# Conditioned two-layer transformer trunk with top-64 indexed attention and squared-ReLU MLPs

A Trainium2 kernel in Tile, and a series of changes to it. Each change is traced through the code, then its result is given.

Most weights arrive by DMA into `raw` tiles, and `split` divides each into a float32r high part and a remainder under the tags `whi` and `wlo`, four slots each, so that two or three matmuls per product keep most of the float32 precision. A start phase sums the modulation columns in 33 steps and projects the normalised input; the first attention then runs eight groups of four heads through `a_project`, `a_attend` and `a_out`, and the MLPs and a second attention follow. PSUM is eight single-slot bank tags that `bank` hands out in rings, and SBUF intermediates share the `slot` tags of `arena`. `filler` threads the remaining modulation sums between these units. The kernel writes no semaphore: the order comes from tracked reads and writes of tiles and from the release of their slots.

## The inputs

The reference program's inputs, by name, type and shape:

~~~text
x: float32 [1, 256, 2048]
c: float32 [1, 2048]
rel_bias: float32 [32, 32]
ada_w: float32 [2, 2048, 12288]
ada_b: float32 [2, 12288]
norm_g: float32 [2, 4, 2048]
a_w_in: float32 [1, 2048, 912]
a_q_norm: float32 [1, 512]
a_kv_norm: float32 [1, 256]
a_idx_k_norm: float32 [1, 128]
a_w_qb: float32 [1, 512, 4096]
a_w_idx_qb: float32 [1, 512, 2048]
a_w_uk: float32 [1, 32, 256, 128]
a_w_uv: float32 [1, 32, 256, 128]
a_w_out: float32 [1, 4096, 2048]
b_w_in: float32 [1, 2048, 6144]
b_w_out: float32 [1, 2048, 2048]
mlp_w1: float32 [2, 2048, 8192]
mlp_w2: float32 [2, 8192, 2048]
~~~

## The kernel

This version passes the check below. Parts that the changes do not touch are left out, as marked.

~~~python
import math
from contextlib import ExitStack, contextmanager, nullcontext
import concourse.bass as bass
import concourse.tile as tile
from concourse import mybir
from concourse._compat import with_exitstack
from concourse.masks import make_identity
F32 = mybir.dt.float32
F32R = mybir.dt.float32r
BF16 = mybir.dt.bfloat16
AF = mybir.ActivationFunctionType
ALU = mybir.AluOpType
AX = mybir.AxisListType
P = 128
D = 2048
T = 256
NT = T // P
NC = D // P
FF = 4 * D
EPS = 1e-6
HA = 32
HB = 16
HI = 16
QR = 512
KVR = 256
TOPK = 64
WIN = QR + KVR + P + HI
BUCKETS = 32
BIG = 1e30
SENT = -3.0e38
BLK = 512
NB = D // BLK
AW = 1024
RAW = 4
ADA = 4
LEAD = 5
SEGS = ((0, 4), (4, 4), (8, 4), (12, 2), (14, 2))
@with_exitstack
def trunk(ctx: ExitStack, tc: tile.TileContext, x, c, rel_bias, ada_w, ada_b, norm_g, a_w_in, a_q_norm,
# ... lines 40 to 42 left out
    const = ctx.enter_context(tc.tile_pool(name="const", bufs=1))
    wp = ctx.enter_context(tc.tile_pool(name="wp", bufs=1))
    work = ctx.enter_context(tc.tile_pool(name="work", bufs=2))
    small = ctx.enter_context(tc.tile_pool(name="small", bufs=4))
    dram = ctx.enter_context(tc.tile_pool(name="dram", bufs=1, space=bass.MemoryType.DRAM))
    def uid(prefix, _n=[0]):
        _n[0] += 1
        return f"{prefix}_{_n[0]}"
    ident = const.tile([P, P], F32, name="ident")
    make_identity(nc, ident)
    ones = const.tile([P, P], F32, name="ones")
    nc.vector.memset(ones, 1.0)
    ones_r = const.tile([P, P], F32R, name="ones_r")
    nc.scalar.activation(ones_r, ones, AF.Copy)
    neg_ones = const.tile([P, P], F32, name="neg_ones")
    nc.vector.memset(neg_ones, -1.0)
    neg_tri = const.tile([P, P], F32, name="neg_tri")
    nc.gpsimd.affine_select(out=neg_tri, in_=neg_ones, pattern=[[-1, P]], compare_op=ALU.is_ge,
                            fill=0.0, base=0, channel_multiplier=1)
    big_ident = const.tile([P, P], BF16, name="big_ident")
    nc.vector.tensor_scalar(big_ident, ident, BIG, None, op0=ALU.mult)
    flip = const.tile([P, P], F32, name="flip")
# ... lines 65 to 67 left out
    big_flip = const.tile([P, P], BF16, name="big_flip")
    nc.vector.tensor_scalar(big_flip, flip, BIG, None, op0=ALU.mult)
    ident_b = const.tile([P, P], BF16, name="ident_b")
    nc.vector.tensor_copy(ident_b, ident)
    strict = const.tile([P, P], BF16, name="strict")
# ... lines 73 to 75 left out
    mhalf = const.tile([P, NT], F32, name="mhalf")
    nc.vector.memset(mhalf, -0.5)
    xs = [[const.tile([P, BLK], F32, name=f"x_{t}_{j}") for j in range(NB)] for t in range(NT)]
    def raw_tile():
        return wp.tile([P, 1024], F32, tag="raw", name=uid("raw"), bufs=RAW)
    def part_tiles():
        return (wp.tile([P, 1024], F32R, tag="whi", name=uid("whi"), bufs=4),
                wp.tile([P, 1024], F32R, tag="wlo", name=uid("wlo"), bufs=4))
    def fetch(src, a, n):
        half = a // 2
        raws = [raw_tile() for _ in range(2)]
        for i, raw in enumerate(raws):
            nc.sync.dma_start(out=raw[:, :half * n].rearrange("p (a n) -> p a n", a=half),
                              in_=src[:, i * half:(i + 1) * half])
        return raws
    def halves(raws, a, n, into=None):
        res = []
        half = a // 2
        w = slice(0, half * n)
        for i, raw in enumerate(raws):
            hi, lo = into[i] if into else part_tiles()
            split(hi[:, w], lo[:, w], raw[:, w])
            for k in range(half):
                res.append((hi[:, k * n: (k + 1) * n], lo[:, k * n: (k + 1) * n]))
        return res
    def rows(w, k0, k1, c0, c1):
        return w.rearrange("(a p) n -> p a n", p=P)[:, k0:k1, c0:c1]
    def mm3(o, sh, sl, mh, ml, start, stop):
        nc.tensor.matmul(o, sh, mh, start=start, stop=False, skip_group_check=True)
        nc.tensor.matmul(o, sh, ml, start=False, stop=False, skip_group_check=True)
        nc.tensor.matmul(o, sl, mh, start=False, stop=stop, skip_group_check=True)
    def split(dst_hi, dst_lo, src):
        return (nc.scalar.activation(dst_hi, src, AF.Copy).ins,
                nc.vector.tensor_sub(dst_lo, src, dst_hi.bitcast(F32)).ins)
    def inv_rms(ss, n):
        w = ss.shape[-1]
        v = small.tile([P, w], F32, tag="v", name=uid("v"))
        nc.vector.tensor_scalar(v, ss, 1.0 / n, EPS, op0=ALU.mult, op1=ALU.add)
        r = small.tile([P, w], F32, tag="r", name=uid("r"))
        nc.gpsimd.tensor_tensor(r, v, mhalf[:, :w], op=ALU.pow)
        return r
    psum = ctx.enter_context(tc.tile_pool(name="psum", bufs=1, space=bass.MemoryType.PSUM))
    rings = {}
    def banks(**kinds):
        rings.clear()
        rings.update({kind: [list(b), 0] for kind, b in dict(kinds, h=(4, 5), x=(6, 7)).items()})
    def bank(kind, name):
        ring = rings[kind]
        ring[1] += 1
        return psum.tile([P, BLK], F32, tag=f"bank{ring[0][(ring[1] - 1) % len(ring[0])]}", name=uid(name))
    def small_ps(name, tag="s"):
        return bank(tag, name)
    banks(f=(0, 1), m=(2, 3), lg=(4, 5), s=(6,), av=(7,), col=(4, 5))
    crow = work.tile([16, P], F32, tag="rows", name="crow")
    nc.sync.dma_start(out=crow, in_=c.rearrange("o (a p) -> (o a) p", p=P))
    def columns(src_rows, n, name):
        p = small_ps(name)
        nc.tensor.transpose(p[:, :n], src_rows, ident[:n, :n])
        col = const.tile([P, n], F32, name=f"{name}_col")
        nc.vector.tensor_copy(col, p[:, :n])
        return col
    ccol = columns(crow, 16, "c")
    cs = const.tile([P, NC], F32, name="cs")
# ... lines 139 to 143 left out
    sp = sp_.enter_context(tc.tile_pool(name="start", bufs=1))
# ... lines 145 to 148 left out
    for i, (src, n, name) in enumerate(small_rows):
        r_ = sp.tile([P, P], F32, name=f"{name}_row")
        nc.scalar.dma_start(out=r_[:n], in_=src)
        small_rows[i] = (r_[:n], n, name)
    kvncol = const.tile([P, 2], F32, name="kvncol")
    nc.scalar.dma_start(out=kvncol, in_=a_kv_norm.rearrange("o (p k) -> p (o k)", k=2))
    ikncol = const.tile([P, 1], F32, name="ikncol")
    nc.scalar.dma_start(out=ikncol, in_=a_idx_k_norm.rearrange("o p -> p o"))
    rb = sp.tile([BUCKETS, HA], F32, name="rb")
    nc.gpsimd.dma_start(out=rb, in_=rel_bias)
    bk = sp.tile([BUCKETS, 3 * P], F32, name="bk")
    nc.gpsimd.dma_start(out=bk, in_=bucket)
    tab = sp.tile([HA, 3 * P], F32, name="tab")
    tab_d = dram.tile([HA, 3 * P], F32, name="tab_d")
    mods = {}
    gates = {}
    def add_row(acc, w, k, cs):
        if k == 0:
            nc.vector.tensor_scalar(acc, w, cs[:, 0:1], None, op0=ALU.mult)
        else:
            nc.vector.scalar_tensor_tensor(acc, w, cs[:, k:k + 1], acc, op0=ALU.mult, op1=ALU.add)
    def ada_columns(l, p, c0, acc, j):
        if (l, p) not in mods:
            mods[l, p] = const.tile([P, NC], F32, name=f"mod_{l}_{p}")
# ... lines 173 to 182 left out
    def gate_begin(l, p, c0):
        if c0 == 0:
            gates[l, p] = adap.tile([P, D], F32, tag="gg", name=f"gg_{l}_{p}", bufs=1)
            gi = 1 if p == 2 else 3
            nc.gpsimd.dma_start(out=gates[l, p], in_=norm_g[l, gi:gi + 1, :].to_broadcast([P, D]))
        b = work.tile([P, BLK], F32, tag="gb", name=uid("gb"), bufs=1)
        for j in range(2):
            nc.gpsimd.dma_start(out=b[32 * j:32 * j + 1], in_=ada_b[l:l + 1, p * D + c0 + j * BLK:
                                                                   p * D + c0 + (j + 1) * BLK])
        return b
    def gate_split(acc, j):
        both = work.tile([P, 2, T], F32R, tag="gb", name=uid("ahl"), bufs=1)
        split(both[:, 0], both[:, 1], acc[:, j * T:(j + 1) * T])
        return both
    def gate_end(l, p, c0, j, both):
        g = gates[l, p][:, c0 + j * T:c0 + (j + 1) * T]
        ps = small_ps("gate")[:, :T]
        nc.tensor.matmul(ps, ones_r, both[:, 0], start=True, stop=False)
        nc.tensor.matmul(ps, ones_r, both[:, 1], start=False, stop=True)
        nc.vector.tensor_mul(g, ps, g)
    class Filler:
        def __init__(self, parts):
            self.loads = [(l, p, half, k) for l, p in parts for half in range(D // AW) for k in range(NC)]
            self.steps = [(l, p, half, k) for l, p in parts for half in range(D // AW)
                          for k in range(NC + self.ends(p))]
            self.summed = 0
            self.ahead = [(l, p) for l, p in parts]
            self.loaded = []
            self.done = 0
            self.limit = 0
            self.per = self.due = 0.0
            self.acc = None
            self.held = False
        def load(self):
            l, p, half, k = self.loads[len(self.loaded)]
            w = adap.tile([P, AW], F32, tag="adaw", name=uid("adaw"), bufs=ADA)
            c0 = p * D + half * AW
            nc.sync.dma_start(out=w, in_=ada_w[l, k * P:(k + 1) * P, c0:c0 + AW])
            self.loaded.append(w)
        def set(self, parts, units, after=0):
            self.finish()
            for _ in range(parts):
                self.limit += D // AW * (NC + self.ends(self.ahead.pop(0)[1]))
            self.per = (self.limit - self.done) / units
            self.due = -self.per * after
        def step(self):
# ... lines 229 to 241 left out
            if k == 0:
                self.acc = adap.tile([P, AW], F32, tag="acc", name=uid("acc"), bufs=1)
# ... lines 244 to 255 left out
        def ends(p):
            return 4 if p in (2, 5) else 2
        def tick(self, weight=1):
            self.due += self.per * weight
            while self.due >= 1.0:
                self.due -= 1.0
                if self.done < self.limit:
                    self.step()
        def finish(self):
            while self.done < self.limit:
                self.step()
    filler = Filler([(0, 2), (0, 3), (0, 4), (0, 5), (1, 1), (1, 0), (1, 2), (1, 4), (1, 3), (1, 5)])
    prepared = []
    def prepare(src, a, n):
        prepared.append(unit(src, a, n))
    def unit(src, a, n, weight=1, into=None):
        if prepared:
            return prepared.pop()
        r = halves(fetch(src, a, n), a, n, into)
        filler.tick(weight)
        return r
    def s_piece(u, xk, nf, ps_tiles, n):
        for f in range(nf):
            o = ps_tiles[f // 2][:, (f % 2) * T:(f % 2 + 1) * T]
            fs = slice(f * P, (f + 1) * P)
            for k, hi, lo in u:
                xh, xl = xk(k)
                mm3(o, hi[:, fs], lo[:, fs], xh, xl, start=(k == 0 and f % 2 == 0), stop=(k == n - 1))
    def m_piece(u, xk, ps_tiles, n, tiles=range(NT)):
        for t in tiles:
            ts_ = slice(t * P, (t + 1) * P)
            o = ps_tiles[t]
            for k, hi, lo in u:
                xh, xl = xk(k)
                nc.tensor.matmul(o, xh[:, ts_], hi, start=(k == 0), stop=False)
                nc.tensor.matmul(o, xl[:, ts_], hi, start=False, stop=False)
                nc.tensor.matmul(o, xh[:, ts_], lo, start=False, stop=(k == n - 1))
    def out_part(w, k0, n, xk, yt, gate, ss, blocks, first, last, tags=("m",), early=None, ahead=None, hold=()):
        units, pt = {}, {}
        for d, tag in zip(blocks, tags):
            units[d] = []
            for u in range(0, n, 4):
                into = None
                if hold and d == blocks[0]:
                    held = [pair_tile(i, "w").rearrange("p a b t -> p (a b t)") for i in hold]
                    into = [held[:2], held[2:]]
                parts = unit(rows(w, k0 + u, k0 + u + 4, d * BLK, (d + 1) * BLK), 4, BLK, into=into)
                units[d].append([(u + i, hi, lo) for i, (hi, lo) in enumerate(parts)])
            pt[d] = [bank(tag, "m") for _ in range(NT)]
        if early:
            early()
        end = last and blocks[-1] == NB - 1
        if not end:
            for d in blocks:
                for u in units[d]:
                    m_piece(u, xk, pt[d], n)
        for t in range(NT):
            if end:
                for d in blocks:
                    m_piece(sum(units[d], []), xk, pt[d], n, (t,))
            for d in blocks:
                y = yt[t][d]
                if first:
                    nc.scalar.activation(y, pt[d][t], AF.Copy)
                else:
                    nc.vector.tensor_add(y, pt[d][t], y)
                if last:
                    sq = work.tile([P, BLK], F32, tag="sq", name=uid("sq"), bufs=1)
                    nc.scalar.activation(sq, y, AF.Square, accum_out=ss[t][:, d:d + 1])
            if end:
                s = small.tile([P, 1], F32, tag="s1", name=uid("s1"))
                nc.vector.reduce_sum(s, ss[t], axis=AX.X)
                r = inv_rms(s, D)
            if last:
                for d in blocks:
                    nc.vector.tensor_mul(yt[t][d], yt[t][d], gate[:, d * BLK:(d + 1) * BLK])
            if end:
                for j in range(NB):
                    nc.vector.scalar_tensor_tensor(xs[t][j], yt[t][j], r, xs[t][j], op0=ALU.mult, op1=ALU.add)
                if ahead:
                    xr[t] = norm(t)
                    ahead(t)
    def new_y(pool):
        yt = [[pool.tile([P, BLK], F32, tag="y", name=uid("y"), bufs=NT * NB) for _ in range(NB)] for _ in range(NT)]
        ss = [small.tile([P, NB], F32, tag="ss", name=uid("ss")) for _ in range(NT)]
        return yt, ss
    def norm(t):
        ss = small.tile([P, NB], F32, tag="ss2", name=uid("ss2"))
        for j in range(NB):
            sq = work.tile([P, BLK], F32, tag="sq", name=uid("sq"), bufs=1)
            nc.scalar.activation(sq, xs[t][j], AF.Square, accum_out=ss[:, j:j + 1])
        s = small.tile([P, 1], F32, tag="s1", name=uid("s1"))
        nc.vector.reduce_sum(s, ss, axis=AX.X)
        return inv_rms(s, D)
    def x_transposed(r, j, half, tag, xn):
        for t in range(NT):
            if half == 0:
                xn[t] = work.tile([P, BLK], F32, tag="xn", name=uid("xn"))
                nc.scalar.activation(xn[t], xs[t][j], AF.Copy, scale=r[t])
        ps = small_ps("hT", tag)
        for i in range(2):
            for t in range(NT):
                k = 2 * half + i
                nc.tensor.transpose(ps[:, i * T + t * P:i * T + (t + 1) * P], xn[t][:, k * P:(k + 1) * P], ident)
        return ps.rearrange("p (a t) -> p a t", a=2)
    def modulate(i, o, x_, a, b):
        if i % 2:
            return nc.scalar.activation(o, x_, AF.Identity, scale=a, bias=b)
        return nc.vector.tensor_scalar(o, x_, a, b, op0=ALU.mult, op1=ALU.add)
    xr, pace, first32 = {}, {"quiet": [None, None]}, {}
    def next_h(a, b):
        hts = [arena.tile([P, 4, 2, T], F32R, tag=f"h{j}", name=uid("h")) for j in range(4)]
        late32 = arena.tile([P, 2, 4, P], F32, tag="slot18", name=uid("late32"))
        def features(t, j):
            xn = work.tile([P, BLK], F32, tag="xn", name=uid("xn"))
            nc.scalar.activation(xn, xs[t][j], AF.Copy, scale=xr[t])
            ps = bank("h", "hT")
            for i in range(4):
                nc.tensor.transpose(ps[:, i * P:(i + 1) * P], xn[:, i * P:(i + 1) * P], ident)
            if t == 1 and j < 2:
                h32 = late32[:, j]
            else:
                h32 = work.tile([P, 4, P], F32, tag="h32", name=uid("h32"))
# ... lines 379 to 382 left out
            return h32
        def parts(t, j, h32):
            tsl = slice(t * P, (t + 1) * P)
            split(hts[j][:, :, 0, tsl], hts[j][:, :, 1, tsl], h32)
        def ahead(t):
            for j in range(2):
                first32[t, j] = features(t, j)
            if t == 1:
                pace["hold"] = list(pace["quiet"])
                filler.held = True
                for g in ((0, 0), (0, 1), (1, 0), (1, 1)):
                    parts(*g, first32[g])
                for g in ((0, 2), (0, 3), (1, 2), (1, 3)):
                    parts(*g, features(*g))
        return hts, ahead
    @contextmanager
    def quiet(what="hold"):
        with tc.issue_after(pace[what][0]), tc.issue_after(pace[what][1]):
            yield
    def pair_tile(i, name):
        return arena.tile([P, 2, 2, T], F32R, tag=f"slot{i}", name=uid(name))
    def first_units(src, slots):
        res = []
        for u in range(len(slots) // 2):
            for i in range(2):
                raw = arena.tile([P, 2, BLK], F32, tag=f"slot{slots[2 * u + i]}", name=uid("w"))
                nc.sync.dma_start(out=raw, in_=src(u)[:, 2 * i:2 * i + 2])
                res += [raw[:, 0], raw[:, 1]]
        return res
    def first_products(ps_tiles, ws):
        for t in range(NT):
            for k, w in enumerate(ws):
                nc.tensor.matmul(ps_tiles[t], first32[t, k // 4][:, k % 4], w, start=(k == 0), stop=False)
    def h_of(hts):
        return lambda k: (hts[k // 4][:, k % 4, 0, :], hts[k // 4][:, k % 4, 1, :])
    xT = sp.tile([P, NC, T], F32, name="xT")
    W2 = WIN - BLK
    pq = [bank("m", "pq") for _ in range(NT)]
    pk = [bank("f", "pk") for _ in range(NT)]
    mod = const.tile([P, 2, NC], F32, name="mod_start")
    mods[0, 0], mods[0, 1] = mod[:, 0], mod[:, 1]
    bcols, wa, acc, win, h32s = [], {}, {}, {}, {}
    steps = []
    for g, (_, n) in enumerate(SEGS):
        r = 8 // n
        rs = [r] * (NC // r) if g < len(SEGS) - 1 else [r] * (NC // r - 1) + [r // 2] * 2
        steps += [(g, sum(rs[:i]), r_) for i, r_ in enumerate(rs)]
    last_step = {g: i for i, (g, *_) in enumerate(steps)}
    def start_load(i):
        g, k, r = steps[i]
        k0, n = SEGS[g]
        w = sp.tile([P, 4 * BLK], F32, tag="w", name=uid("w"), bufs=LEAD + 1)
        wa[i] = w[:, :2 * r * n * P].rearrange("p (r a n) -> p r a n", r=r, a=2)
        for p in range(2):
            c0 = p * D + k0 * P
            nc.sync.dma_start(out=wa[i][:, :, p], in_=rows(ada_w[0], k, k + r, c0, c0 + n * P))
    def start_w_in(g):
        k0, n = SEGS[g]
        w = sp.tile([P, 4, WIN], F32, tag="win", name=uid("win"), bufs=2)
        nc.sync.dma_start(out=w[:, :n], in_=rows(a_w_in[0], k0, k0 + n, 0, WIN))
        win.update((k0 + i, w[:, i]) for i in range(n))
    def start_sum(i):
        g, k, r = steps[i]
        n = SEGS[g][1]
        on_pe = 1 if i == len(steps) - 1 else 0
        if k == 0:
            acc[g] = (sp.tile([P, 2 * BLK], F32, tag="acc", name=uid("acc"), bufs=2)[:, :2 * n * P],
                      bank("col", "col"))
        a_, ps = acc[g]
        for j in range(r - on_pe):
            add_row(a_, wa[i][:, j].rearrange("p a n -> p (a n)"), k + j, cs)
        last = i == last_step[g]
        for j in range(r - on_pe, r):
            for c_ in range(2 * n):
                nc.tensor.matmul(ps[:, c_:c_ + 1], wa[i][:, j, c_ // n, (c_ % n) * P:(c_ % n + 1) * P],
                                 cs[:, k + j:k + j + 1], start=(c_ == 0), stop=False,
                                 skip_group_check=True)
        if last:
            for c_ in range(2 * n):
                nc.tensor.matmul(ps[:, c_:c_ + 1], a_[:, c_ * P:(c_ + 1) * P], ones[:, 0:1],
                                 start=(on_pe == 0 and c_ == 0), stop=True, skip_group_check=True)
    def start_x():
        r = [norm(t) for t in range(NT)]
        xn = {}
        for j in range(NB):
            for half in range(2):
                ps = x_transposed(r, j, half, "av", xn)
                nc.scalar.activation(xT[:, 4 * j + 2 * half:4 * j + 2 * half + 2], ps, AF.Copy)
    def start_h(g):
        k0, n = SEGS[g]
        ks = slice(k0, k0 + n)
        b_ = bcols[0][:, :2 * NC].rearrange("p (a k) -> p a k", a=2)[:, :, ks]
        nc.vector.tensor_add(mod[:, :, ks], acc[g][1][:, :2 * n].rearrange("p (a k) -> p a k", a=2), b_)
        nc.vector.scalar_tensor_tensor(mod[:, 1, ks], mod[:, 1, ks], 1.0, gcol[:, ks], op0=ALU.add, op1=ALU.mult)
        h = sp.tile([P, 4, T], F32, tag="h", name=uid("h"), bufs=2)
        for i in range(n):
            k = k0 + i
            modulate(i if n == 2 else 1, h[:, i], xT[:, k], mod[:, 1, k:k + 1], mod[:, 0, k:k + 1])
            h32s[k] = h[:, i]
    def start_product(k, o, w_, c0, t):
        nc.tensor.matmul(o[t][:, :w_], h32s[k][:, t * P:(t + 1) * P], win[k][:, c0:c0 + w_],
                         start=(k == 0), stop=(k == NC - 1))
    outs = ((pq, BLK, 0), (pk, W2, BLK))
    waiting = []
    for i in range(len(steps) + LEAD):
        if i < len(steps):
            start_load(i)
            g, k, _ = steps[i]
            if k == 4:
                start_w_in(g)
        if i == 1:
            for t in range(NT):
                for j in range(NB):
                    nc.sync.dma_start(out=xs[t][j], in_=x[0, t * P:(t + 1) * P, j * BLK:(j + 1) * BLK])
        done = i - LEAD
        if done < 0:
            continue
        start_sum(done)
        g = steps[done][0]
        if done - 1 == last_step.get(g - 1):
            start_h(g - 1)
            waiting += range(SEGS[g - 1][0], sum(SEGS[g - 1]))
        for _ in range(1 if SEGS[g][1] == 4 else 2):
            if waiting:
                k = waiting.pop(0)
                for t in range(NT):
                    for o in outs:
                        start_product(k, *o, t)
        if done == 1:
# ... lines 512 to 514 left out
        if done == 9:
# ... lines 516 to 518 left out
            nc.gpsimd.dma_start(out=tab_d, in_=tab)
    start_h(len(SEGS) - 1)
    waiting += range(SEGS[-1][0], NC)
    for o in outs:
        for t in range(NT):
            for k in waiting:
                start_product(k, *o, t)
    qi_units = [halves(fetch(rows(a_w_idx_qb[0], 0, 4, u * BLK, (u + 1) * BLK), 4, BLK), 4, BLK) for u in range(2)]
    sp_.close()
    adap = ctx.enter_context(tc.tile_pool(name="adap", bufs=1, reuse_waits="tile"))
    ypool = ctx.enter_context(tc.tile_pool(name="ypool", bufs=1, reuse_waits="tile"))
    arena = ctx.enter_context(tc.tile_pool(name="arena", bufs=1, reuse_waits="tile"))
    filler.set(3, 60)
    qlat = arena.tile([P, 4, 2, T], F32R, tag="h0", name="qlat")
    q_tile, k_tile, v_tile = [arena.tile([P, 2, 2, BLK], F32, tag=f"h{j}", name=uid("qkv")) for j in range(1, 4)]
    ckv = pair_tile(8, "ckv")
    misc = arena.tile([P, 2 * BLK], F32, tag="slot9", name="misc")
    kidx, score = misc[:, :T], misc[:, T:T + 3 * P]
    mask, mask_t = [misc[:, i:i + 3 * P // 2].bitcast(BF16) for i in (T + 3 * P, 2 * BLK - 3 * P // 2)]
    lg_tile, pT_tile = [arena.tile([P, 2, BLK], F32, tag=f"slot{i}", name=uid("lg")) for i in (14, 15)]
    widx = const.tile([P, NT, HI], F32, name="widx")
    sums = [small.tile([P, NB], F32, tag="ss", name=uid("ss")) for _ in range(NT)]
    for t in range(NT):
        tsl = slice(t * P, (t + 1) * P)
        ss = sums[t]
        sq = work.tile([P, BLK], F32, tag="sq", name=uid("sq"), bufs=1)
        nc.scalar.activation(sq, pq[t], AF.Square, accum_out=ss[:, 0:1])
        r = inv_rms(ss[:, 0:1], QR)
        xn = work.tile([P, BLK], F32, tag="xn", name=uid("xn"))
        nc.scalar.activation(xn, pq[t], AF.Copy, scale=r)
        ps = small_ps("qT", "av")
        for i in range(4):
            nc.tensor.transpose(ps[:, i * P:(i + 1) * P], xn[:, i * P:(i + 1) * P], ident)
        h32 = work.tile([P, 4, P], F32, tag="h32", name=uid("h32"))
        nc.vector.tensor_mul(h32, ps.rearrange("p (a b) -> p a b", a=4), qncol.unsqueeze(2).to_broadcast([P, 4, P]))
        split(qlat[:, :, 0, tsl], qlat[:, :, 1, tsl], h32)
    for t in range(NT):
        tsl = slice(t * P, (t + 1) * P)
        ss = sums[t]
        sq = work.tile([P, BLK], F32, tag="sq", name=uid("sq"), bufs=1)
        nc.scalar.activation(sq[:, :KVR], pk[t][:, :KVR], AF.Square, accum_out=ss[:, 1:2])
        r = inv_rms(ss[:, 1:2], KVR)
        xn = work.tile([P, BLK], F32, tag="xn", name=uid("xn"))
        nc.scalar.activation(xn[:, :KVR], pk[t][:, :KVR], AF.Copy, scale=r)
        kx = xn[:, KVR:KVR + P]
        nc.scalar.activation(kx, pk[t][:, KVR:KVR + P], AF.Copy, accum_out=ss[:, 2:3])
        mean = small.tile([P, 1], F32, tag="mean", name=uid("mean"))
        nc.vector.tensor_scalar(mean, ss[:, 2:3], 1.0 / P, None, op0=ALU.mult)
        nc.vector.tensor_scalar(kx, kx, mean, None, op0=ALU.subtract)
        sq = work.tile([P, BLK], F32, tag="sq", name=uid("sq"), bufs=1)
        nc.scalar.activation(sq[:, :P], kx, AF.Square, accum_out=ss[:, 3:4])
        r = inv_rms(ss[:, 3:4], P)
        nc.vector.tensor_scalar(kx, kx, r, None, op0=ALU.mult)
        nc.vector.tensor_scalar(widx[:, t], pk[t][:, KVR + P:W2], HI ** -0.5 * P ** -0.5, None, op0=ALU.mult)
        ps = small_ps("kvT", "lg")
        for i in range(2):
            nc.tensor.matmul(ps[:, i * P:(i + 1) * P], xn[:, i:KVR:2], flip, start=True, stop=True)
        nc.tensor.transpose(ps[:, 2 * P:3 * P], kx, ident)
        h32 = work.tile([P, 4, P], F32, tag="h32", name=uid("h32"))
# ... lines 578 to 580 left out
        split(ckv[:, :, 0, rsl], ckv[:, :, 1, rsl], h32[:, :2])
        nc.vector.tensor_scalar(kidx[:, tsl], ps[:, 2 * P:3 * P], ikncol, None, op0=ALU.mult)
    q_of = lambda k: (qlat[:, k, 0, :], qlat[:, k, 1, :])
    kv_of = lambda k: (ckv[:, k, 0, :], ckv[:, k, 1, :])
    rng = ((slice(0, P), slice(0, P)), (slice(P, 3 * P), slice(0, 2 * P)))
    for u in range(4):
        if u < len(qi_units):
            parts = qi_units[u]
            filler.tick(1.5)
        else:
            parts = unit(rows(a_w_idx_qb[0], 0, 4, u * BLK, (u + 1) * BLK), 4, BLK, 1.5)
        pf = [bank("f", "qi") for _ in range(2)]
        s_piece([(k, hi, lo) for k, (hi, lo) in enumerate(parts)], q_of, 4, pf, 4)
        for a in range(2):
            qi = q_tile[:, u % 2, a].rearrange("p (a t) -> p a t", a=2)
            nc.scalar.activation(qi, pf[a].rearrange("p (a t) -> p a t", a=2), AF.Copy)
            for b in range(2):
                h = u * 4 + a * 2 + b
# ... lines 599 to 602 left out
                rl = work.tile([P, 3 * P], F32, tag="h32", name=uid("rl"))
                nc.scalar.activation(rl, ps[:, :3 * P], AF.Relu)
                for t in range(NT):
                    o = score[:, rng[t][0]]
                    wcol = widx[:, t, h:h + 1]
                    if h == 0:
                        nc.vector.tensor_scalar(o, rl[:, rng[t][0]], wcol, None, op0=ALU.mult)
                    else:
                        nc.vector.scalar_tensor_tensor(o, rl[:, rng[t][0]], wcol, o, op0=ALU.mult, op1=ALU.add)
    krng = ((slice(0, P), slice(P, 2 * P)), (slice(P, 3 * P), slice(0, 2 * P)))
    uk_src = a_w_uk[0].rearrange("h (p k) d -> p h (k d)", k=2)
    uv_src = a_w_uv[0].rearrange("h (p k) d -> p h (k d)", k=2)
    QS = P ** -0.5
    def a_project(hq):
        qparts = unit(rows(a_w_qb[0], 0, 4, hq * BLK, (hq + 1) * BLK), 4, BLK)
        khi, klo = a_kv_unit(uk_src, hq)
        vhi, vlo = a_kv_unit(uv_src, hq)
        qk = []
        for a in range(2):
            pf = bank("f", "pqT")
            s_piece([(k, hi[:, a * 2 * P:(a + 1) * 2 * P], lo[:, a * 2 * P:(a + 1) * 2 * P])
                     for k, (hi, lo) in enumerate(qparts)], q_of, 2, [pf], 4)
            qT = q_tile[:, hq % 2, a].rearrange("p (a t) -> p a t", a=2)
            nc.scalar.activation(qT, pf.rearrange("p (a t) -> p a t", a=2), AF.Copy, scale=QS)
            pf = bank("f", "pkT")
            for b in range(2):
                for k in range(2):
                    xh, xl = kv_of(k)
                    h = a * 2 + b
                    mm3(pf[:, b * T:(b + 1) * T], khi[:, h, k * P:(k + 1) * P], klo[:, h, k * P:(k + 1) * P],
                        xh, xl, start=(b == 0 and k == 0), stop=(k == 1))
            kT = k_tile[:, hq % 2, a].rearrange("p (a t) -> p a t", a=2)
            nc.scalar.activation(kT, pf.rearrange("p (a t) -> p a t", a=2), AF.Copy)
            qk.append((qT, kT))
        vt = []
        pv = [bank("m", "pv") for _ in range(NT)]
        vu = [(k, vhi[:, :, k * P:(k + 1) * P], vlo[:, :, k * P:(k + 1) * P]) for k in range(2)]
        m_piece(vu, kv_of, [p_.rearrange("p (h d) -> p h d", h=4) for p_ in pv], 2)
        for t in range(NT):
            v = v_tile[:, hq % 2, t]
            nc.scalar.activation(v, pv[t], AF.Copy)
            vt.append(v)
        return qk, vt
    biases, o_tile = {}, {}
    def a_attend(hq, hl, qk, vt):
        a, b = divmod(hl, 2)
        qT, kT = qk[a]
        if hl == 0:
            biases[0] = arena.tile([P, 2, 2, T], F32, tag=f"slot{12 + hq % 2}", name=uid("bias"))
        if b == 0:
            nc.gpsimd.dma_start(out=biases[0][:, a], in_=bass.AP(tensor=tab_d.tensor,
                                                                 offset=tab_d.offset + (4 * hq + hl) * 3 * P,
                                                                 ap=[[1, P], [3 * P, 2], [1, T]]))
            o_tile[0] = pair_tile((11, 16, 17, 18, 10)[(2 * hq + a) % 5], "o")
        bias = biases[0][:, a]
        ps = small_ps("lg", "lg")
        kw = dict(skip_group_check=True)
        for t in range(NT):
            f, ks = krng[t]
            nc.tensor.matmul(ps[:, f], qT[:, b, t * P:(t + 1) * P], kT[:, b, ks], start=(t == 0), stop=False, **kw)
        for i in range(3):
            f = slice(i * P, (i + 1) * P)
            nc.tensor.matmul(ps[:, f], mask_t[:, f], big_flip, start=False, stop=(i == 2), **kw)
        lg = lg_tile[:, hl % 2, :3 * P]
        st = small.tile([P, 6], F32, tag="st", name=uid("st"))
        for t in range(NT):
            f, _ = krng[t]
            nc.vector.tensor_tensor_reduce(lg[:, f], ps[:, f], bias[:, b, :(t + 1) * P], 1.0, -3.4e38,
                                           ALU.add, ALU.max, st[:, t:t + 1])
        nc.vector.tensor_scalar(st[:, 2:4], st[:, 0:2], -1.0, None, op0=ALU.mult)
        for t in range(NT):
            f, _ = krng[t]
            nc.scalar.activation(lg[:, f], lg[:, f], AF.Exp, bias=st[:, 2 + t:3 + t], accum_out=st[:, 4 + t:5 + t])
        rc = small.tile([P, 2], F32, tag="rc", name=uid("rc"))
        nc.vector.reciprocal(rc, st[:, 4:6])
        for t in range(NT):
            f, _ = krng[t]
            nc.scalar.activation(lg[:, f], lg[:, f], AF.Copy, scale=rc[:, t:t + 1])
        ps = small_ps("pT")
        for i, j in enumerate((0, 2, 1)):
            nc.tensor.transpose(ps[:, i * P:(i + 1) * P], lg[:, j * P:(j + 1) * P], ident)
        pT = pT_tile[:, hl % 2, :3 * P]
        nc.scalar.activation(pT, ps[:, :3 * P], AF.Copy)
        ps = small_ps("av", "av")
        hs = slice(hl * P, (hl + 1) * P)
        nc.tensor.matmul(ps[:, :T], vt[1][:, hs], pT[:, :T], start=True, stop=False, **kw)
        nc.tensor.matmul(ps[:, P:T], vt[0][:, hs], pT[:, T:], start=False, stop=True, **kw)
        o = o_tile[0][:, b]
        split(o[:, 0], o[:, 1], ps[:, :T])
        o_tiles[hq].append(o)
        filler.tick(0.33)
    def a_kv_unit(src, hq):
        raw = raw_tile()
        nc.sync.dma_start(out=raw.rearrange("p (h n) -> p h n", h=4), in_=src[:, 4 * hq:4 * hq + 4, :])
        hi, lo = part_tiles()
        split(hi, lo, raw)
        filler.tick(0.5)
        return hi.rearrange("p (h n) -> p h n", h=4), lo.rearrange("p (h n) -> p h n", h=4)
    def o_of(tiles):
        return lambda k: (tiles[k][:, 0], tiles[k][:, 1])
    projected = a_project(0)
    for s in (slice(0, P), slice(2 * P, 3 * P)):
        nc.gpsimd.affine_select(out=score[:, s], in_=score[:, s], pattern=[[-1, P]], compare_op=ALU.is_ge,
                                fill=SENT, base=0, channel_multiplier=1)
    for t in range(NT):
        o = score[:, rng[t][0]]
        for _ in range(TOPK // 8):
            m8 = small.tile([P, 8], F32, tag="m8", name=uid("m8"))
# ... lines 711 to 716 left out
    ps = small_ps("mt").bitcast(BF16)
    for i, j in enumerate((0, 2, 1)):
        nc.tensor.transpose(ps[:, i * P:(i + 1) * P], mask[:, j * P:(j + 1) * P], ident_b)
    nc.vector.tensor_copy(mask_t, ps[:, :3 * P])
    yt, ss = new_y(ypool)
    o_tiles = [[] for _ in range(8)]
    def a_out(q, *d, **kw):
        out_part(a_w_out[0], 4 * q, 4, o_of(o_tiles[q]), yt, gates.get((0, 2)), ss, d, q == 0, q == 7,
                 ("x", "f", "m")[-len(d):], **kw)
    for hq in range(8):
        ready, projected = projected, a_project(hq + 1) if hq < 7 else None
        for hl in range(4):
            a_attend(hq, hl, *ready)
            if hq > 0:
                a_out(hq - 1, hl)
    filler.finish()
    a_out(7, 0)
    early = {}
    def load_mlp(l):
        early["mlp"] = first_units(lambda u: rows(mlp_w1[l], u * 4, u * 4 + 4, 0, BLK), (8, 9, 16, 17))
    def load_b():
        early["b"] = first_units(lambda u: rows(b_w_in[0], u * 4, u * 4 + 4, 2 * D, 2 * D + BLK), (8, 9, 10, 11))
    hts, ahead = next_h(mods[0, 4], mods[0, 3])
    a_out(7, 1, 2, 3, early=lambda: load_mlp(0), ahead=ahead, hold=(12, 13, 14, 15))
    def mlp(l, hts, parts, load_next, next_mods):
        banks(f=(0, 1, 6, 4), m=(7, 2, 3), s=(5,))
        filler.set(parts, 100, 8)
        hid = {}
        def ff_block(b, following):
            for u in range(4):
                prt = unit(rows(mlp_w1[l], u * 4, u * 4 + 4, b * BLK, (b + 1) * BLK), 4, BLK)
                if u == 0:
                    pf = [bank("f", "f") for _ in range(4)]
                for f in range(4):
                    fs = slice(f * P, (f + 1) * P)
                    for i, (hi, lo) in enumerate(prt):
                        hb = hts[u][:, i]
                        nc.tensor.matmul(pf[f], hi[:, fs], hb.rearrange("p a t -> p (a t)"),
                                         start=(u == 0 and i == 0), stop=False, skip_group_check=True)
                        nc.tensor.matmul(pf[f][:, :T], lo[:, fs], hb[:, 0], start=False, stop=(u == 3 and i == 3),
                                         skip_group_check=True)
            prepare(following, 4, BLK)
            for a in range(2):
                r = work.tile([P, BLK], F32, tag="xn", name=uid("relu"))
                for i in range(2):
                    f = pf[2 * a + i]
                    rf = r[:, i * T:(i + 1) * T]
                    nc.scalar.activation(rf, f[:, T:], AF.Copy)
                    nc.vector.tensor_add(rf, f[:, :T], rf)
                nc.scalar.activation(r, r, AF.Relu)
                nc.scalar.activation(r, r, AF.Square)
                o = pair_tile(8 + (2 * b + a) % 8, "hid")
                split(o[:, :, 0], o[:, :, 1], r.rearrange("p (a t) -> p a t", a=2))
                for i in range(2):
                    hid[b * 4 + a * 2 + i] = (o[:, i, 0], o[:, i, 1])
        def ff_first():
            pm = [bank("m", "fm") for _ in range(NT)]
            first_products(pm, early.pop("mlp"))
            for u in range(2, 4):
                with quiet():
                    prt = unit(rows(mlp_w1[l], u * 4, u * 4 + 4, 0, BLK), 4, BLK)
                m_piece([(u * 4 + i, hi, lo) for i, (hi, lo) in enumerate(prt)], h_of(hts), pm, NC)
            o = [pair_tile(8 + a, "hid") for a in range(2)]
            for t in range(NT):
                r = work.tile([P, BLK], F32, tag="xn", name=uid("relu"))
# ... lines 782 to 793 left out
        NG, NF = 8, FF // P
        gate_key = (l, 5)
        ff_first()
        ff_block(1, rows(mlp_w1[l], 0, 4, 2 * BLK, 3 * BLK))
        def out(k0, n, *d, last=False, **kw):
            out_part(mlp_w2[l], k0, n, lambda k: hid[k0 + k], yt, gates.get(gate_key), ss, d, k0 == 0, last,
                     ("x", "f", "m")[-len(d):], **kw)
        for g in range(NG - 1):
            for half in range(2):
                d = 2 * half
                ff_block(2 * (g + 1) + half, rows(mlp_w2[l], g * 8, g * 8 + 4, d * BLK, (d + 1) * BLK))
                for d in range(2 * half, 2 * half + 2):
                    out(g * 8, 8, d)
        banks(f=(0, 1), m=(2, 3), s=(4, 5))
        k0 = (NG - 1) * 8
        if next_mods:
            for d in range(NB):
                out(k0, 4, d)
            k0 += 4
        filler.finish()
        out(k0, NF - k0, 0, last=True)
# ... lines 815 to 828 left out
    def b_project(hq):
        res = {}
        for part, tag in ((2, "v"), (0, "q"), (1, "k")) if hq == 0 else ((0, "q"), (1, "k"), (2, "v")):
# ... lines 832 to 848 left out
            both = arena.tile([P, 2, BLK], F32, tag=f"slot{12 + 2 * 'vkq'.index(tag) + hq % 2}", name=uid(tag))
# ... lines 850 to 855 left out
    def b_attend(hq, pair):
# ... lines 857 to 859 left out
        both = arena.tile([P, 2, 3 * P], F32, tag=("slot18", "e")[pair[0] // 2], name=uid("e"))
# ... lines 861 to 888 left out
    def b_out(hq):
        for d in ((0,), (1,), (2,), (3,)) if hq < 3 else ((0,), (1, 2, 3)):
            kw = {}
            if d == (1, 2, 3):
                hts, ahead = next_h(mods[1, 4], mods[1, 3])
                handed.append(hts)
                kw = dict(early=lambda: load_mlp(1), ahead=ahead, hold=(12, 13, 14, 15))
            out_part(b_w_out[0], 4 * hq, 4, o_of(o_tiles[hq]), yt, gates.get((1, 2)), ss, d, hq == 0, hq == 3,
                     ("x", "f", "m")[-len(d):],
                     **kw)
            yield
# ... lines 900 to 923 left out
_INS = ["x", "c", "rel_bias", "ada_w", "ada_b", "norm_g", "a_w_in", "a_q_norm", "a_kv_norm", "a_idx_k_norm",
        "a_w_qb", "a_w_idx_qb", "a_w_uk", "a_w_uv", "a_w_out", "b_w_in", "b_w_out", "mlp_w1", "mlp_w2"]
_OUTS = [((1, T, D), "float32")]
def _bucket_of_distance():
    import numpy as _np
    hot = _np.zeros((BUCKETS, 3 * P), _np.float32)
    for m in range(3 * P):
        d = max(m - (P - 1), 0)
        b = d
        if d >= BUCKETS // 2:
            b = BUCKETS // 2 + int(math.log(d / 16) / math.log(128 / 16) * 16)
            b = min(b, BUCKETS - 1)
        hot[b, m] = 1.0
    return hot
def kernel(**inputs):
# ... lines 939 to 945 left out
    for name in _INS + ["bucket"]:
        a = _bucket_of_distance() if name == "bucket" else _np.ascontiguousarray(inputs[name])
        arrays[f"in_{name}_dram"] = a
        args.append(nc.dram_tensor(f"in_{name}_dram", a.shape, _mybir.dt.from_np(a.dtype), kind="ExternalInput").ap())
    for i, (shape, dtype) in enumerate(_OUTS):
        dt = _mybir.dt.from_np(_np.dtype(dtype))
        args.append(nc.dram_tensor(f"out_{i}_dram", shape, dt, kind="ExternalOutput").ap())
# ... lines 953 to 958 left out
~~~

## The check

Each version is built for the chip and then run in the instruction-level simulator with its race detector on. The run must end, and the outputs must be finite and agree with the reference within bounds. A version can fail by a data race (a PSUM bank conflict among them), a semaphore race, a deadlock, NaN or inf, wrong values, a read of memory that it has not written, or a refusal by the build. The simulator fills memory that was never written with NaN and refuses most reads of bytes that still belong to an earlier tile. Tile gives a tile its slot at its first write; tiles of one tag take their slots in the order in which the code first writes them, while other ready work may be reordered; a deadlock over slots is found when the kernel is built.

## Change 1, to the kernel above

~~~diff
--- before.py
+++ after.py
@@ -624,6 +624,7 @@
                      for k, (hi, lo) in enumerate(qparts)], q_of, 2, [pf], 4)
             qT = q_tile[:, hq % 2, a].rearrange("p (a t) -> p a t", a=2)
             nc.scalar.activation(qT, pf.rearrange("p (a t) -> p a t", a=2), AF.Copy, scale=QS)
+            yield
             pf = bank("f", "pkT")
             for b in range(2):
                 for k in range(2):
@@ -634,6 +635,7 @@
             kT = k_tile[:, hq % 2, a].rearrange("p (a t) -> p a t", a=2)
             nc.scalar.activation(kT, pf.rearrange("p (a t) -> p a t", a=2), AF.Copy)
             qk.append((qT, kT))
+            yield
         vt = []
         pv = [bank("m", "pv") for _ in range(NT)]
         vu = [(k, vhi[:, :, k * P:(k + 1) * P], vlo[:, :, k * P:(k + 1) * P]) for k in range(2)]
@@ -642,9 +644,10 @@
             v = v_tile[:, hq % 2, t]
             nc.scalar.activation(v, pv[t], AF.Copy)
             vt.append(v)
-        return qk, vt
+        projected[hq] = qk, vt
     biases, o_tile = {}, {}
-    def a_attend(hq, hl, qk, vt):
+    def a_attend(hq, hl):
+        qk, vt = projected[hq]
         a, b = divmod(hl, 2)
         qT, kT = qk[a]
         if hl == 0:
@@ -653,7 +656,6 @@
             nc.gpsimd.dma_start(out=biases[0][:, a], in_=bass.AP(tensor=tab_d.tensor,
                                                                  offset=tab_d.offset + (4 * hq + hl) * 3 * P,
                                                                  ap=[[1, P], [3 * P, 2], [1, T]]))
-            o_tile[0] = pair_tile((11, 16, 17, 18, 10)[(2 * hq + a) % 5], "o")
         bias = biases[0][:, a]
         ps = small_ps("lg", "lg")
         kw = dict(skip_group_check=True)
@@ -678,15 +680,19 @@
         for t in range(NT):
             f, _ = krng[t]
             nc.scalar.activation(lg[:, f], lg[:, f], AF.Copy, scale=rc[:, t:t + 1])
+        yield
         ps = small_ps("pT")
         for i, j in enumerate((0, 2, 1)):
             nc.tensor.transpose(ps[:, i * P:(i + 1) * P], lg[:, j * P:(j + 1) * P], ident)
         pT = pT_tile[:, hl % 2, :3 * P]
         nc.scalar.activation(pT, ps[:, :3 * P], AF.Copy)
+        yield
         ps = small_ps("av", "av")
         hs = slice(hl * P, (hl + 1) * P)
         nc.tensor.matmul(ps[:, :T], vt[1][:, hs], pT[:, :T], start=True, stop=False, **kw)
         nc.tensor.matmul(ps[:, P:T], vt[0][:, hs], pT[:, T:], start=False, stop=True, **kw)
+        if b == 0:
+            o_tile[0] = pair_tile((11, 16, 17, 18, 10)[(2 * hq + a) % 5], "o")
         o = o_tile[0][:, b]
         split(o[:, 0], o[:, 1], ps[:, :T])
         o_tiles[hq].append(o)
@@ -700,7 +706,13 @@
         return hi.rearrange("p (h n) -> p h n", h=4), lo.rearrange("p (h n) -> p h n", h=4)
     def o_of(tiles):
         return lambda k: (tiles[k][:, 0], tiles[k][:, 1])
-    projected = a_project(0)
+    projected = {}
+    attention_order = ExitStack()
+    attention_order.enter_context(tc.manual_schedule(engines={mybir.EngineType.PE}))
+    for _ in a_project(0):
+        pass
+    project = a_project(1)
+    next(project), next(project)
     for s in (slice(0, P), slice(2 * P, 3 * P)):
         nc.gpsimd.affine_select(out=score[:, s], in_=score[:, s], pattern=[[-1, P]], compare_op=ALU.is_ge,
                                 fill=SENT, base=0, channel_multiplier=1)
@@ -723,12 +735,30 @@
     def a_out(q, *d, **kw):
         out_part(a_w_out[0], 4 * q, 4, o_of(o_tiles[q]), yt, gates.get((0, 2)), ss, d, q == 0, q == 7,
                  ("x", "f", "m")[-len(d):], **kw)
-    for hq in range(8):
-        ready, projected = projected, a_project(hq + 1) if hq < 7 else None
-        for hl in range(4):
-            a_attend(hq, hl, *ready)
-            if hq > 0:
-                a_out(hq - 1, hl)
+    heads = [divmod(h, 4) for h in range(32)]
+    outs = []
+    before = None
+    for hq, hl in heads + [(8, 0)]:
+        now = a_attend(hq, hl) if hq < 8 else None
+        if now:
+            next(now)
+        if outs:
+            a_out(*outs.pop(0))
+        if before:
+            next(before)
+        next(project, None)
+        if before:
+            next(before, None)
+        if hl == 0 and hq > 0:
+            outs += [(hq - 1, d) for d in range(NB)] if hq < 8 else []
+        if hl == 3:
+            for _ in project:
+                pass
+            project = a_project(hq + 2) if hq < 6 else iter(())
+        before = now
+    for o_ in outs:
+        a_out(*o_)
+    attention_order.close()
     filler.finish()
     a_out(7, 0)
     early = {}
~~~

The change makes `a_project` and `a_attend` generators, interleaves their pieces with `a_out` under a fixed PE order, and moves `o_tile[0]`'s allocation to just before its first write. Two things are to be checked: whether every `whi`/`wlo` slot `a_out` needs is freed by matmuls earlier in that PE order, and whether `o_tile[0]` names the right pair when each head's `split` runs.

`part_tiles` gives tag `whi` four slots. Before its first `yield`, `a_project` calls `unit` for the query block (two `whi` tiles) and `a_kv_unit` twice (one each), so it takes all four, and then runs only the `pqT` matmuls of `a` = 0. The query tiles are read again at `a` = 1, the key tile in both `pkT` passes, and the value tile in the `m_piece` after the last `yield`.

`a_project(2)` is first advanced at head (1, 0), which also fills `outs`. At head (1, 1) `a_out(*outs.pop(0))` stands before `next(project, None)`. Its `unit` needs `whi` slots, and each of the four waits for a matmul of a later `a_project(2)` section. The fixed PE order puts `a_out`'s matmuls ahead of those. The matmul waits for its `split`, the `split` for a slot, and the slot for a matmul behind the first one.

`o_tile[0]` is bound in the third section at `b == 0`. Third sections run in head order, so the odd head finds its own pair. The build stops on the `whi` circle.

Verdict: it deadlocks.

Result: the version deadlocked.

~~~text
DeadlockException: Deadlock detected!
Tile bias_483_2424 (needed by I-2425, InstDMACopy from kernel.py::656) is waiting for a slot of tag 'slot13' of pool 'arena' (bufs=1); all of that tag's slots are held by bias_314_1590.
Tile gg_0_5_5332 (needed by I-5333, InstDMACopy from kernel.py::187) is waiting for a slot of tag 'gg' of pool 'adap' (bufs=1); all of that tag's slots are held by gg_0_2_746.
Tile w_950_4637 (needed by I-4638, InstDMACopy from kernel.py::409) is waiting for a slot of tag 'slot8' of pool 'arena' (bufs=1); all of that tag's slots are held by ckv_111_638.
Tile w_951_4639 (needed by I-4640, InstDMACopy from kernel.py::409) is waiting for a slot of tag 'slot9' of pool 'arena' (bufs=1); all of that tag's slots are held by misc_639.
[cut]
~~~

## Change 2, to the kernel above

~~~diff
--- before.py
+++ after.py
@@ -614,16 +614,17 @@
     uv_src = a_w_uv[0].rearrange("h (p k) d -> p h (k d)", k=2)
     QS = P ** -0.5
     def a_project(hq):
-        qparts = unit(rows(a_w_qb[0], 0, 4, hq * BLK, (hq + 1) * BLK), 4, BLK)
+        both = lambda pf: pf.rearrange("p (a t) -> p a t", a=2)
+        qk, vt = ([], []), []
+        parts = unit(rows(a_w_qb[0], 0, 4, hq * BLK, (hq + 1) * BLK), 4, BLK)
+        pf = [bank("f", "pqT") for _ in range(2)]
+        s_piece([(k, hi, lo) for k, (hi, lo) in enumerate(parts)], q_of, 4, pf, 4)
+        for a in range(2):
+            qk[0].append(both(q_tile[:, hq % 2, a]))
+            nc.scalar.activation(qk[0][a], both(pf[a]), AF.Copy, scale=QS)
+        yield
         khi, klo = a_kv_unit(uk_src, hq)
-        vhi, vlo = a_kv_unit(uv_src, hq)
-        qk = []
         for a in range(2):
-            pf = bank("f", "pqT")
-            s_piece([(k, hi[:, a * 2 * P:(a + 1) * 2 * P], lo[:, a * 2 * P:(a + 1) * 2 * P])
-                     for k, (hi, lo) in enumerate(qparts)], q_of, 2, [pf], 4)
-            qT = q_tile[:, hq % 2, a].rearrange("p (a t) -> p a t", a=2)
-            nc.scalar.activation(qT, pf.rearrange("p (a t) -> p a t", a=2), AF.Copy, scale=QS)
             pf = bank("f", "pkT")
             for b in range(2):
                 for k in range(2):
@@ -631,20 +632,20 @@
                     h = a * 2 + b
                     mm3(pf[:, b * T:(b + 1) * T], khi[:, h, k * P:(k + 1) * P], klo[:, h, k * P:(k + 1) * P],
                         xh, xl, start=(b == 0 and k == 0), stop=(k == 1))
-            kT = k_tile[:, hq % 2, a].rearrange("p (a t) -> p a t", a=2)
-            nc.scalar.activation(kT, pf.rearrange("p (a t) -> p a t", a=2), AF.Copy)
-            qk.append((qT, kT))
-        vt = []
+            qk[1].append(both(k_tile[:, hq % 2, a]))
+            nc.scalar.activation(qk[1][a], both(pf), AF.Copy)
+        yield
+        vhi, vlo = a_kv_unit(uv_src, hq)
         pv = [bank("m", "pv") for _ in range(NT)]
         vu = [(k, vhi[:, :, k * P:(k + 1) * P], vlo[:, :, k * P:(k + 1) * P]) for k in range(2)]
         m_piece(vu, kv_of, [p_.rearrange("p (h d) -> p h d", h=4) for p_ in pv], 2)
         for t in range(NT):
-            v = v_tile[:, hq % 2, t]
-            nc.scalar.activation(v, pv[t], AF.Copy)
-            vt.append(v)
-        return qk, vt
+            vt.append(v_tile[:, hq % 2, t])
+            nc.scalar.activation(vt[t], pv[t], AF.Copy)
+        projected[hq] = list(zip(*qk)), vt
     biases, o_tile = {}, {}
-    def a_attend(hq, hl, qk, vt):
+    def a_attend(hq, hl):
+        qk, vt = projected[hq]
         a, b = divmod(hl, 2)
         qT, kT = qk[a]
         if hl == 0:
@@ -653,7 +654,6 @@
             nc.gpsimd.dma_start(out=biases[0][:, a], in_=bass.AP(tensor=tab_d.tensor,
                                                                  offset=tab_d.offset + (4 * hq + hl) * 3 * P,
                                                                  ap=[[1, P], [3 * P, 2], [1, T]]))
-            o_tile[0] = pair_tile((11, 16, 17, 18, 10)[(2 * hq + a) % 5], "o")
         bias = biases[0][:, a]
         ps = small_ps("lg", "lg")
         kw = dict(skip_group_check=True)
@@ -678,15 +678,19 @@
         for t in range(NT):
             f, _ = krng[t]
             nc.scalar.activation(lg[:, f], lg[:, f], AF.Copy, scale=rc[:, t:t + 1])
+        yield
         ps = small_ps("pT")
         for i, j in enumerate((0, 2, 1)):
             nc.tensor.transpose(ps[:, i * P:(i + 1) * P], lg[:, j * P:(j + 1) * P], ident)
         pT = pT_tile[:, hl % 2, :3 * P]
         nc.scalar.activation(pT, ps[:, :3 * P], AF.Copy)
+        yield
         ps = small_ps("av", "av")
         hs = slice(hl * P, (hl + 1) * P)
         nc.tensor.matmul(ps[:, :T], vt[1][:, hs], pT[:, :T], start=True, stop=False, **kw)
         nc.tensor.matmul(ps[:, P:T], vt[0][:, hs], pT[:, T:], start=False, stop=True, **kw)
+        if b == 0:
+            o_tile[0] = pair_tile((11, 16, 17, 18, 10)[(2 * hq + a) % 5], "o")
         o = o_tile[0][:, b]
         split(o[:, 0], o[:, 1], ps[:, :T])
         o_tiles[hq].append(o)
@@ -700,7 +704,13 @@
         return hi.rearrange("p (h n) -> p h n", h=4), lo.rearrange("p (h n) -> p h n", h=4)
     def o_of(tiles):
         return lambda k: (tiles[k][:, 0], tiles[k][:, 1])
-    projected = a_project(0)
+    projected = {}
+    attention_order = ExitStack()
+    attention_order.enter_context(tc.manual_schedule(engines={mybir.EngineType.PE}))
+    for _ in a_project(0):
+        pass
+    project = a_project(1)
+    next(project), next(project)
     for s in (slice(0, P), slice(2 * P, 3 * P)):
         nc.gpsimd.affine_select(out=score[:, s], in_=score[:, s], pattern=[[-1, P]], compare_op=ALU.is_ge,
                                 fill=SENT, base=0, channel_multiplier=1)
@@ -723,12 +733,30 @@
     def a_out(q, *d, **kw):
         out_part(a_w_out[0], 4 * q, 4, o_of(o_tiles[q]), yt, gates.get((0, 2)), ss, d, q == 0, q == 7,
                  ("x", "f", "m")[-len(d):], **kw)
-    for hq in range(8):
-        ready, projected = projected, a_project(hq + 1) if hq < 7 else None
-        for hl in range(4):
-            a_attend(hq, hl, *ready)
-            if hq > 0:
-                a_out(hq - 1, hl)
+    heads = [divmod(h, 4) for h in range(32)]
+    outs = []
+    before = None
+    for hq, hl in heads + [(8, 0)]:
+        now = a_attend(hq, hl) if hq < 8 else None
+        if now:
+            next(now)
+        if outs:
+            a_out(*outs.pop(0))
+        if before:
+            next(before)
+        next(project, None)
+        if before:
+            next(before, None)
+        if hl == 0 and hq > 0:
+            outs += [(hq - 1, d) for d in range(NB)] if hq < 8 else []
+        if hl == 3:
+            for _ in project:
+                pass
+            project = a_project(hq + 2) if hq < 6 else iter(())
+        before = now
+    for o_ in outs:
+        a_out(*o_)
+    attention_order.close()
     filler.finish()
     a_out(7, 0)
     early = {}
~~~

The change regroups `a_project` into query, key and value steps, makes it and `a_attend` generators interleaved with `a_out` under a fixed PE order, and allocates `o_tile[0]` later. Two things are to be checked: whether `o_tile[0]` names the right pair at each head's `split`, and whether the `whi`/`wlo` tiles of each `a_project` step have had their last read before `a_out` needs their slots.

Only the third section of `a_attend` binds `o_tile[0]`, at `b == 0`, right before `o = o_tile[0][:, b]`. Head h reaches that section one loop trip after its first, through `next(before, None)`, so third sections run in head order and an odd head finds the pair its even neighbour bound. Pairs rotate over five `slot` tags. Counting trips from 0, `a_out(q, 3)` runs at trip 4q + 8 for q below 7, and later pairs, where there are any, write the tags of group q at trips 4q + 11 and 4q + 13, after that last read.

The query step takes two of four `whi` slots, and `s_piece` with four 128-column slices reads both completely before the `yield`. The key step takes one and reads it in the two `pkT` passes before its `yield`. The value step takes one and reads it in `m_piece`. Each `a_out` of the loop takes two and consumes them in its own `m_piece`. `wlo` tiles have the same readers.

So a `split` that waits for a slot waits only for matmuls earlier in the PE order than the ones it feeds, and no circle can form over these tags.

Verdict: it passes the check.

Result: the version passed the check.

## Change 3, on top of change 2

~~~diff
--- before.py
+++ after.py
@@ -654,6 +654,7 @@
             nc.gpsimd.dma_start(out=biases[0][:, a], in_=bass.AP(tensor=tab_d.tensor,
                                                                  offset=tab_d.offset + (4 * hq + hl) * 3 * P,
                                                                  ap=[[1, P], [3 * P, 2], [1, T]]))
+            o_tile[0] = pair_tile((11, 16, 17, 18, 10)[(2 * hq + a) % 5], "o")
         bias = biases[0][:, a]
         ps = small_ps("lg", "lg")
         kw = dict(skip_group_check=True)
@@ -710,7 +711,7 @@
     for _ in a_project(0):
         pass
     project = a_project(1)
-    next(project), next(project)
+    next(project)
     for s in (slice(0, P), slice(2 * P, 3 * P)):
         nc.gpsimd.affine_select(out=score[:, s], in_=score[:, s], pattern=[[-1, P]], compare_op=ALU.is_ge,
                                 fill=SENT, base=0, channel_multiplier=1)
~~~

The change adds a `pair_tile` call for `o_tile[0]` in the first section of `a_attend` and advances `a_project(1)` once instead of twice before the mask is built. Two things are to be checked: whether `projected[1]` is set before `a_attend(1, 0)` reads it, and whether each head's `split`, after its yields, writes a half of `o_tile[0]` that no other live head uses.

The loop calls `next(project, None)` once per head. After one early `next`, head (0, 0) runs the key step of `a_project(1)` and head (0, 1) the value step, which sets `projected[1]`. `a_attend(1, 0)` starts three heads later, so this place holds.

The third section keeps its own `if b == 0:` call, so an even head binds `o_tile[0]` twice. At head (0, 2) `next(now)` binds a tile of tag `slot16`; then head 1's third section, with `b` = 1, writes half 1 of that tile, which takes the tag's one slot. At head (0, 3) head 2's third section binds a second `slot16` tile, and its `split` waits for the first to be released.

The first tile's half is `o_tiles[0][1]`, read by `a_out(0, 0)` to `a_out(0, 3)`, which begin at head (1, 1). On the PE they stand behind head 3's value matmuls. Those need bank 7, the only `av` bank, held until head 2's `split` reads it. That `split` waits for `slot16`, so the circle is closed. `a_out(0, 0)` also reads head 2's unwritten half.

Verdict: it deadlocks.

Result: the version deadlocked.

~~~text
DeadlockException: Deadlock detected!
Tile bias_489_2430 (needed by I-2431, InstDMACopy from kernel.py::654) is waiting for a slot of tag 'slot13' of pool 'arena' (bufs=1); all of that tag's slots are held by bias_316_1592.
Tile gg_0_5_5348 (needed by I-5349, InstDMACopy from kernel.py::187) is waiting for a slot of tag 'gg' of pool 'adap' (bufs=1); all of that tag's slots are held by gg_0_2_746.
Tile w_966_4653 (needed by I-4654, InstDMACopy from kernel.py::409) is waiting for a slot of tag 'slot8' of pool 'arena' (bufs=1); all of that tag's slots are held by ckv_111_638.
Tile w_967_4655 (needed by I-4656, InstDMACopy from kernel.py::409) is waiting for a slot of tag 'slot9' of pool 'arena' (bufs=1); all of that tag's slots are held by misc_639.
[cut]
~~~

## Change 4, on top of change 2

~~~diff
--- before.py
+++ after.py
@@ -710,7 +710,7 @@
     for _ in a_project(0):
         pass
     project = a_project(1)
-    next(project), next(project)
+    next(project)
     for s in (slice(0, P), slice(2 * P, 3 * P)):
         nc.gpsimd.affine_select(out=score[:, s], in_=score[:, s], pattern=[[-1, P]], compare_op=ALU.is_ge,
                                 fill=SENT, base=0, channel_multiplier=1)
~~~

The change advances `a_project(1)` by one step instead of two before the mask is built, leaving its remaining steps to the head loop. Two things are to be checked: whether `projected[1]` is set before `a_attend(1, 0)` reads it, and whether the `whi`/`wlo` slots taken by the key and value steps can be freed in the fixed PE order before later units need them.

`for _ in a_project(0)` runs that generator to its end, and the single `next(project)` runs the query step of `a_project(1)`. In the head loop `next(project, None)` is not guarded by `before`, so head (0, 0) runs the key step and head (0, 1) the value step, whose last line sets `projected[hq]` for `hq` = 1. Heads (0, 2) and (0, 3) find the generator exhausted. `a_attend(1, 0)` looks up `projected[1]` at its first `next`, three heads after it was set.

Tag `whi` has four slots. The query step takes two, and its `s_piece` reads both before the `yield`. The key step takes one, read by both `pkT` passes before its `yield`; the value step takes one, read by `m_piece` in that same step.

`outs` stays empty until the end of head (1, 0), so the key and value steps meet no `a_out` matmuls. From head (1, 1) on, each `a_out` of the loop takes two slots and reads them in its own `m_piece`. Every slot a unit waits for is released by matmuls ahead of that unit's readers in the PE order, so each wait ends.

Verdict: it passes the check.

Result: the version passed the check.

## Change 5, to the kernel above

~~~diff
--- before.py
+++ after.py
@@ -438,13 +438,14 @@
             nc.sync.dma_start(out=wa[i][:, :, p], in_=rows(ada_w[0], k, k + r, c0, c0 + n * P))
     def start_w_in(g):
         k0, n = SEGS[g]
-        w = sp.tile([P, 4, WIN], F32, tag="win", name=uid("win"), bufs=2)
-        nc.sync.dma_start(out=w[:, :n], in_=rows(a_w_in[0], k0, k0 + n, 0, WIN))
-        win.update((k0 + i, w[:, i]) for i in range(n))
+        for k in range(k0, k0 + n, 2):
+            w = sp.tile([P, 2, WIN], F32, tag="win", name=uid("win"), bufs=5)
+            nc.sync.dma_start(out=w, in_=rows(a_w_in[0], k, k + 2, 0, WIN))
+            win.update((k + i, w[:, i]) for i in range(2))
     def start_sum(i):
         g, k, r = steps[i]
         n = SEGS[g][1]
-        on_pe = 1 if i == len(steps) - 1 else 0
+        on_pe = 1 if i >= len(steps) - 3 else 0
         if k == 0:
             acc[g] = (sp.tile([P, 2 * BLK], F32, tag="acc", name=uid("acc"), bufs=2)[:, :2 * n * P],
                       bank("col", "col"))
~~~

The change loads `a_w_in` as two-row-block `win` tiles in five slots and has the last three steps, not only the last, sum one block on the PE. Two things are to be checked: whether each `win` slot's earlier products precede its reload in an order that can complete, and whether the `start` flags in `start_sum` keep every partial sum in `ps` across those steps.

The row blocks make eight `win` tiles of two in five slots. The last three reload the slots of blocks 0-1, 2-3 and 4-5, at `i` = 18, 25 and 29. The products of those blocks are issued at `i` = 13-14, 15-16 and 21-22, and they need only loads issued before the reloads. These waits end.

`SEGS` gives 8 + 8 + 8 + 4 + 5 = 33 steps, and `i >= len(steps) - 3` selects the steps at `k` = 8, 12 and 14, all of the last group with one `ps`. Each puts its last block on the PE: blocks 11, 13 and 15. Each writes columns 0 to 3 with `start=(c_ == 0)`. The Trainium skill's page "PSUM — Partial Sum Buffer" says that a starting matmul clears the written bits of the whole 2 KiB bank in its quadrants, and that a later one overwrites where the bit is clear.

So the second step replaces block 11's product in all four columns, and the third replaces block 13's. The closing matmuls add `a_`, which holds blocks 0-10, 12 and 14. `mod` for feature blocks 14 and 15 lacks two of sixteen terms, and the output is wrong.

Verdict: it gives wrong values.

Result: the version gave wrong values.

~~~text
output 0 (1, 256, 2048): relative error 9.930e-02 (under 2e-2 is asked for); farthest at (0, 255, 599): -2.897963047027588 for -4.301529884338379
~~~
